# A change to a kernel

A Trainium2 kernel in Tile for eight cores. Each change is traced through the code before it is run; then its result is given, and at the end why.

## The inputs

From the reference program:

~~~python
D_MODEL = 1024
BATCH = 1
SEQ = 256
DEPTH = 2
HEAD_DIM = 64
N_ATTN_HEADS = 8
N_SGU_GROUPS = 8
ATTN_WIDTH = N_ATTN_HEADS * HEAD_DIM
SGU_WIDTH = N_SGU_GROUPS * HEAD_DIM
MIX_WIDTH = ATTN_WIDTH + SGU_WIDTH
IN_COLS = 3 * ATTN_WIDTH + N_ATTN_HEADS + 2 * SGU_WIDTH
Q_BLOCK = 128
CHUNK = 128
D_FF_DENSE = 2816
N_EXPERTS = 8
TOP_K = 2
D_FF_EXPERT = 3584
N_MOD = 6
EPS = 1e-6
N_DENSE = (DEPTH + 1) // 2
N_MOE = DEPTH // 2
kernel_name = "hybrid_fox_sgu_moe_block"
_drawn_inputs = setup_float32
def setup_float32(seed: int = 0) -> dict:
    key = jax.random.key(0)
    ks = jax.random.split(key, 24)
    f32 = jnp.float32
    D = D_MODEL
    def nrm(k, shape, scale):
        return jax.random.normal(k, shape, f32) * scale
    def gain(k, shape):
        return 1.0 + 0.02 * jax.random.normal(k, shape, f32)
    return {
        "x": jax.random.normal(ks[0], (BATCH, SEQ, D), f32),
        "c": jax.random.normal(ks[1], (BATCH, D), f32),
        "w_ada": nrm(ks[2], (DEPTH, D, N_MOD * D), 0.1 * D ** -0.5),
        "b_ada": nrm(ks[3], (DEPTH, N_MOD * D), 0.01),
        "g_pre_mix": gain(ks[4], (DEPTH, D)),
        "g_post_mix": gain(ks[5], (DEPTH, D)),
        "g_pre_ffn": gain(ks[6], (DEPTH, D)),
        "g_post_ffn": gain(ks[7], (DEPTH, D)),
        "w_in": nrm(ks[8], (DEPTH, D, IN_COLS), D ** -0.5),
        "b_forget": jax.random.uniform(ks[9], (DEPTH, N_ATTN_HEADS), f32, 1.0, 5.0),
        "g_v": gain(ks[10], (DEPTH, SGU_WIDTH)),
        "w_spatial": nrm(ks[11], (DEPTH, N_SGU_GROUPS, CHUNK, CHUNK), 0.5 * CHUNK ** -0.5),
        "b_spatial": 1.0 + nrm(ks[12], (DEPTH, N_SGU_GROUPS, CHUNK), 0.1),
        "g_out_attn": gain(ks[13], (DEPTH, ATTN_WIDTH)),
        "g_out_sgu": gain(ks[14], (DEPTH, SGU_WIDTH)),
        "w_out": nrm(ks[15], (DEPTH, MIX_WIDTH, D), MIX_WIDTH ** -0.5),
        "w_gate_up_dense": nrm(ks[16], (N_DENSE, D, 2 * D_FF_DENSE), D ** -0.5),
        "w_down_dense": nrm(ks[17], (N_DENSE, D_FF_DENSE, D), D_FF_DENSE ** -0.5),
        "w_router": nrm(ks[18], (N_MOE, D, N_EXPERTS), D ** -0.5),
        "w_gate_up_exp": nrm(ks[19], (N_MOE, N_EXPERTS, D, 2 * D_FF_EXPERT), D ** -0.5),
        "w_down_exp": nrm(ks[20], (N_MOE, N_EXPERTS, D_FF_EXPERT, D), D_FF_EXPERT ** -0.5),
    }
def setup_float32(seed=0):
    import zlib
    import numpy as np
    out = dict(_drawn_inputs(seed))
    spreads = {}
    factors = {'g_v': 2.96}
    for name, (base, spread) in spreads.items():
        noise = np.random.default_rng([zlib.crc32(name.encode()), seed]).standard_normal(out[name].shape)
        drawn = base * np.exp(spread * noise) if base else spread * noise
        out[name] = __import__('jax').numpy.asarray(drawn.astype(out[name].dtype))
    for name, factor in factors.items():
        out[name] = (out[name] * factor).astype(out[name].dtype)
    return out
def setup_inputs():
    return {k: jnp.asarray(v).astype(jnp.bfloat16) for k, v in setup_float32(0).items()}
~~~

## The kernel

This version passes the check below.

~~~python
from concourse import mybir, bass
from concourse.masks import make_identity
A = ("core_a", "core_b", "hbm")
BF = mybir.dt.bfloat16
F16 = mybir.dt.float16
F32 = mybir.dt.float32
U32 = mybir.dt.uint32
ACT = mybir.ActivationFunctionType
OP = mybir.AluOpType
AX = mybir.AxisListType
EPS = 1e-6
RG = [list(range(8))]
LNEXP = "natural_log_exp_and_others"
GELU = "gelu_apprx_tanh_and_others"
SILU = "silu_and_others"
GC = 0.044715
GS = 2 * 0.7978845608028654
def input_shard_spec():
    return {
        "b_forget": (None, A),
        "g_v": (None, A),
        "w_spatial": (None, A, None, None),
        "b_spatial": (None, A, None),
        "g_out_attn": (None, A),
        "g_out_sgu": (None, A),
        "w_down_dense": (None, A, None),
        "w_gate_up_exp": (None, "core_a", None, None),
        "w_down_exp": (None, "core_a", ("core_b", "hbm"), None),
    }
def kernel(tc, ins, outs):
    nc = tc.nc
    out = outs[0]
    pid = nc.sync.partition_id()
    quarter = nc.sync.snap(pid % 4)
    vquad = nc.vector.snap(nc.vector.partition_id() // 4)
    with (
        tc.manual_schedule(engines={mybir.EngineType.Activation}),
        tc.sbuf_pool(name="const", bufs=1) as cp,
        tc.sbuf_pool(name="wk", bufs=1) as wk,
        tc.sbuf_pool(name="moe", bufs=2) as mp,
        tc.psum_pool(name="ps", bufs=8) as pp,
    ):
        def psum(shape, dt=F32):
            return pp.tile(shape, dt, name="ps", tag="ps")
        epst = cp.tile([128, 1], F32, name="epst")
        nc.vector.memset(epst[:], EPS)
        def table(name):
            nc.scalar.preload_act_table_set(name)
        def rsqrt(dst, src, scale):
            nc.scalar.activation(dst, src, ACT.Ln, scale=scale, bias=epst[:])
            nc.scalar.activation(dst, dst, ACT.Exp, scale=-0.5)
        queue = []
        def enqueue(dst, srcv):
            queue.append((dst, srcv))
        def release(n, after=None):
            for _ in range(n):
                if not queue:
                    return
                dst, srcv = queue.pop(0)
                if callable(dst):
                    dst = dst()
                d = nc.sync.dma_start(out=dst, in_=srcv)
                if after is not None:
                    tc.add_manual_dep(d.ins, after.ins.name,
                                      mybir.DependencyInfo(mybir.DependencyClass.Sync, mybir.DependencyReason.DATA))
        cstk = cp.tile([8, 128], BF, name="cstk")
        nc.sync.dma_start(out=cstk[:], in_=ins["c"].rearrange("o (k p) -> (o k) p", p=128))
        stk = cp.tile([96, 128], BF, name="stk")
        for i, g in enumerate(["g_pre_mix", "g_post_mix", "g_pre_ffn", "g_post_ffn"]):
            nc.scalar.dma_start(out=stk[16 * i:16 * i + 16, :], in_=ins[g].rearrange("l (k p) -> (l k) p", p=128))
        for r0, n, l, o, st in ((64, 2, 0, 0, 256), (66, 4, 0, 2048, 512), (70, 6, 1, 0, 768)):
            nc.sync.dma_start(out=stk[r0:r0 + n, :],
                              in_=ins["b_ada"][l][bass.ds(pid * st + o, st)].rearrange("(k p) -> k p", p=128))
        nc.scalar.dma_start(out=stk[76:78, 0:64], in_=ins["g_out_attn"][:, :])
        nc.scalar.dma_start(out=stk[76:78, 64:128], in_=ins["g_out_sgu"][:, :])
        nc.scalar.dma_start(out=stk[78:80, 0:64], in_=ins["g_v"][:, :])
        nc.scalar.dma_start(out=stk[78:80, 64:128], in_=ins["g_v"][:, :])
        bfg = cp.tile([128, 2], BF, name="bfg")
        nc.scalar.dma_start(out=bfg[:], in_=ins["b_forget"].rearrange("l o -> (l o)").partition_broadcast(128))
        bsb = cp.tile([128, 2, 128], BF, name="bsb")
        nc.scalar.dma_start(out=bsb[:], in_=ins["b_spatial"].rearrange("l g t -> (l g) t").partition_broadcast(128))
        xnat = wk.tile([128, 2, 1024], BF, name="xnat", tag="xnat")
        nc.sync.dma_start(out=xnat[:], in_=ins["x"][0].rearrange("(b p) d -> p b d", p=128))
        adasrc = [ins["w_ada"][l].rearrange("(k p) f -> p k f", p=128) for l in range(2)]
        wa0a = wk.tile([128, 8, 256], BF, name="wa0a", tag="ed1")
        nc.sync.dma_start(out=wa0a[:], in_=adasrc[0][:, :, bass.ds(pid * 256, 256)])
        wsp = cp.tile([128, 2, 128], BF, name="wsp")
        nc.scalar.dma_start(out=wsp[:], in_=ins["w_spatial"].rearrange("l g t s -> t (l g) s"))
        def mixer_w(l):
            wn = wk.tile([128, 8, 132], BF, name=f"wn{l}", tag="wn")
            wt = wk.tile([128, 8, 192], BF, name=f"wt{l}", tag="wt")
            wo = wk.tile([128, 1024], BF, name=f"wo{l}", tag="wo")
            s = ins["w_in"][l].rearrange("(k p) f -> p k f", p=128)
            for dst, o in ((wn[:, :, 0:64], 1024), (wn[:, :, 64:128], 2056)):
                enqueue(dst, s[:, :, bass.ds(pid * 64 + o, 64)])
            enqueue(wn[:, :, 128:129], s[:, :, bass.ds(pid + 1536, 1)])
            for dst, o in ((wt[:, :, 0:64], 0), (wt[:, :, 64:128], 1544), (wt[:, :, 128:192], 512)):
                enqueue(dst, s[:, :, bass.ds(pid * 64 + o, 64)])
            enqueue(wo[0:64, :], ins["w_out"][l][bass.ds(pid * 64, 64), :])
            enqueue(wo[64:128, :], ins["w_out"][l][bass.ds(pid * 64 + 512, 64), :])
            return wn, wt, wo
        mw = [mixer_w(0), None]
        release(3)
        xo_nat = wk.tile([32, 1024], BF, name="xo_nat", tag="xo_nat")
        nc.sync.dma_start(out=xo_nat[:], in_=ins["x"][0][bass.ds(pid * 32, 32), :])
        wa0b = wk.tile([128, 8, 512], BF, name="wa0b", tag="eg0")
        for h in range(2):
            enqueue(wa0b[:, 4 * h:4 * h + 4, :], adasrc[0][:, 4 * h:4 * h + 4, bass.ds(pid * 512 + 2048, 512)])
        wdg = [wk.tile([128, 8, 352], BF, name=f"wdg{w}", tag=("eg1", "ed2")[w]) for w in range(2)]
        gsrc = ins["w_gate_up_dense"][0].rearrange("(k p) f -> p k f", p=128)
        for w in range(2):
            enqueue(wdg[w][:], gsrc[:, :, bass.ds(pid * 352 + 2816 * w, 352)])
        wdd = wk.tile([128, 3, 1024], BF, name="wdd", tag="oh")
        dsrc = ins["w_down_dense"][0]
        enqueue(wdd[:, 0:2, :], dsrc[0:256, :].rearrange("(c p) d -> p c d", p=128))
        enqueue(wdd[0:96, 2, :], dsrc[256:352, :])
        wa1 = wk.tile([128, 8, 768], BF, name="wa1", tag="eg2")
        for h in range(4):
            enqueue(wa1[:, 2 * h:2 * h + 2, :], adasrc[1][:, 2 * h:2 * h + 2, bass.ds(pid * 768, 768)])
        mw[1] = mixer_w(1)
        wr_b = cp.tile([128, 8, 8], BF, name="wr_b")
        enqueue(wr_b[:], ins["w_router"][0].rearrange("(k p) e -> p k e", p=128))
        FG = ((0, 2), (2, 2), (4, 3))
        ew = {}
        def expert_loads(e, pool):
            s1 = ins["w_gate_up_exp"][0][e].rearrange("(k p) f -> p k f", p=128)
            s2 = ins["w_down_exp"][0][e].rearrange("(c p) d -> p c d", p=128)
            def tiles(g, cn):
                def f():
                    if (e, g) not in ew:
                        ew[e, g] = (pool.tile([128, 8, 2, cn * 128], BF, name=f"eg{g}", tag=f"eg{g}"),
                                    pool.tile([128, cn, 1024], BF, name=f"ed{g}", tag=f"ed{g}"))
                    return ew[e, g]
                return f
            for g, (c0, cn) in enumerate(FG):
                tl = tiles(g, cn)
                for w in range(2):
                    enqueue(lambda tl=tl, w=w: tl()[0][:, :, w, :],
                            s1[:, :, bass.ds(quarter * 896 + (w * 3584 + c0 * 128), cn * 128)])
                enqueue(lambda tl=tl: tl()[1][:], s2[:, c0:c0 + cn, :])
        expert_loads(0, mp)
        expert_loads(1, mp)
        expert_loads(2, wk)
        expert_loads(3, mp)
        table(SILU)
        id32 = cp.tile([128, 128], F32, name="id32")
        make_identity(nc, id32[:])
        idb = cp.tile([128, 128], BF, name="idb")
        nc.vector.tensor_copy(idb[:], id32[:])
        idh = cp.tile([128, 128], F16, name="idh")
        nc.vector.tensor_copy(idh[:], id32[:])
        onesb = cp.tile([128, 128], BF, name="onesb")
        nc.vector.memset(onesb[:], 1.0)
        ones64 = cp.tile([128, 128], BF, name="ones64")
        nc.vector.memset(ones64[:], 1.0 / 64)
        onesh = cp.tile([128, 128], F16, name="onesh")
        nc.vector.memset(onesh[:], 1.0)
        uo = cp.tile([128, 256], F32, name="uo")
        nc.gpsimd.memset(uo[:], 1.0)
        nc.gpsimd.affine_select(out=uo[:, 0:128], in_=uo[:, 0:128], pattern=[[1, 128]], compare_op=OP.is_ge,
                                fill=0.0, base=0, channel_multiplier=-1)
        uh = cp.tile([128, 128], F16, name="uh")
        nc.vector.tensor_copy(uh[:], uo[:, 0:128])
        cb32 = wk.tile([128, 256], F32, name="cb32", tag="hfa")
        nc.gpsimd.memset(cb32[:], 0.0)
        nc.gpsimd.affine_select(out=cb32[:, 128:256], in_=cb32[:, 128:256], pattern=[[-1, 128]], compare_op=OP.is_ge,
                                fill=-1.0e30, base=0, channel_multiplier=1)
        cbb = cp.tile([128, 256], BF, name="cbb")
        nc.vector.tensor_copy(cbb[:], cb32[:])
        iot = cp.tile([128, 128], F32, name="iot")
        nc.gpsimd.iota(iot[:], pattern=[[1, 128]], base=0, channel_multiplier=0, allow_small_or_imprecise_dtypes=True)
        shf = cp.tile([32, 224], F16, name="shf")
        nc.vector.memset(shf[:], 0.0)
        nc.vector.tensor_copy(shf[:, 96:128], id32[0:32, 0:32])
        pc8 = psum([128, 8], BF)
        nc.tensor.transpose(pc8[:], cstk[:], idb[0:8, 0:8])
        csil = cp.tile([128, 8], F32, name="csil")
        nc.scalar.activation(csil[:], pc8[:], ACT.Silu)
        table(LNEXP)
        chl = cp.tile([128, 8, 2], F16, name="chl")
        nc.vector.tensor_copy(chl[:, :, 0], csil[:])
        nc.vector.tensor_tensor(chl[:, :, 1], csil[:], chl[:, :, 0], op=OP.subtract)
        def mod_part(name, w, n, pcol):
            pm = psum([128, n, 2])
            for j in range(n):
                for k in range(8):
                    nc.tensor.matmul(pm[:, j, :], lhsT=w[:, k, j * 128:(j + 1) * 128], rhs=chl[:, k, :],
                                     start=(k == 0), stop=(k == 7))
            mm = cp.tile([128, n], F32, name=f"mm{name}")
            nc.vector.tensor_reduce(mm[:], pm[:], axis=AX.X, op=OP.add)
            fin = nc.vector.tensor_tensor(mm[:], mm[:], PT[:, pcol:pcol + n], op=OP.add)
            ma = cp.tile([128, 8, n], F32, name=f"ma{name}")
            with tc.collective(replica_groups=RG, shared_outs=[ma[:]], sems=1) as cc:
                inc = cc.remote_dma_broadcast_einops(ma[:], mm[:], remote_sem=cc.sems[0], repeat="R p j -> S p R j")
                cc.wait_inc(cc.sems[0], inc, acquire=[ma[:]])
            return ma[:].rearrange("p r j -> p (r j)"), fin
        pT = psum([128, 80], BF)
        nc.tensor.transpose(pT[:], stk[0:80, :], idb[0:80, 0:80])
        PT = cp.tile([128, 80], F32, name="PT")
        nc.vector.tensor_copy(PT[:], pT[:])
        def gain(which, l):
            return PT[:, 16 * which + 8 * l:16 * which + 8 * l + 8]
        def affine(name, which, l, sc):
            t = cp.tile([128, 8], F32, name=name)
            nc.vector.scalar_tensor_tensor(t[:], sc, 1.0, gain(which, l), op0=OP.add, op1=OP.mult)
            return t[:]
        ss = wk.tile([128, 2], F32, name="ss")
        xsq = wk.tile([128, 2, 1024], BF, name="xsq", tag="hT")
        nc.scalar.activation(xsq[:, 0, :], xnat[:, 0, :], ACT.Square, accum_out=ss[:, 0:1])
        nc.vector.scalar_tensor_tensor(xsq[:, 1, :], xnat[:, 1, :], 1.0, xnat[:, 1, :], op0=OP.mult, op1=OP.mult,
                                       accum_out=ss[:, 1:2])
        xr = wk.tile([128, 2], F32, name="xr")
        rsqrt(xr[:], ss[:], 1.0 / 1024)
        ma, fin = mod_part("0a", wa0a, 2, 64)
        release(5, fin)
        dg = wk.tile([128, 2, 2, 128], F16, name="dg", tag="part0")
        for b in range(2):
            nc.vector.tensor_scalar(dg[:, b, 0, :], id32[:], xr[:, b:b + 1], None, op0=OP.mult)
            nc.vector.scalar_tensor_tensor(dg[:, b, 1, :], id32[:], xr[:, b:b + 1], dg[:, b, 0, :],
                                           op0=OP.mult, op1=OP.subtract)
        xs = wk.tile([128, 8, 256], F32, name="xs", tag="oh")
        for k in range(8):
            pk = psum([128, 256])
            for b in range(2):
                for w in range(2):
                    nc.tensor.matmul(pk[:, b * 128:(b + 1) * 128], lhsT=xnat[:, b, k * 128:(k + 1) * 128],
                                     rhs=dg[:, b, w, :], start=(w == 0), stop=(w == 1))
            if k % 2:
                nc.vector.tensor_copy(xs[:, k, :], pk[:])
            else:
                nc.scalar.copy(xs[:, k, :], pk[:])
        table(GELU)
        bfg32 = cp.tile([128, 2], F32, name="bfg32")
        nc.vector.tensor_scalar(bfg32[:], bfg[:], -1.0, None, op0=OP.mult)
        wspT = []
        for l in range(2):
            pw = psum([128, 128], BF)
            nc.tensor.transpose(pw[:], wsp[:, l, :], idb[:])
            t = cp.tile([128, 128], BF, name=f"wspT{l}")
            nc.vector.tensor_tensor(t[:], pw[:], uo[:, 0:128], op=OP.mult)
            wspT.append(t)
        X = cp.tile([128, 8, 32], F32, name="X")
        px = psum([128, 8, 32], BF)
        for k in range(8):
            nc.tensor.transpose(px[:, k, :], xo_nat[:, k * 128:(k + 1) * 128], idb[0:32, 0:32])
        nc.vector.tensor_copy(X[:], px[:])
        def bc_t(v):
            return v.unsqueeze(2).broadcast_to([128, 8, 32])
        def bc_k(v):
            return v.unsqueeze(1).broadcast_to([128, 8, 32])
        def v8(ap):
            return ap.rearrange("p (k t) -> p k t", k=8)
        def rstd(src, tag):
            sq = wk.tile([128, 8, 32], BF, name="sq", tag="sq")
            nc.scalar.activation(sq[:], src, ACT.Square)
            pr = psum([128, 32])
            for k in range(8):
                nc.tensor.matmul(pr[:], lhsT=onesb[:], rhs=sq[:, k, :], start=(k == 0), stop=(k == 7))
            r = wk.tile([128, 32], F32, name="rs", tag=tag)
            rsqrt(r[:], pr[:], 1.0 / 1024)
            return bc_k(r[:])
        def post(y, G):
            rb = rstd(y, "rpost")
            t1 = wk.tile([128, 8, 32], F32, name="t1", tag="t1")
            nc.vector.tensor_tensor(t1[:], y, bc_t(G), op=OP.mult)
            nc.vector.tensor_tensor(t1[:], t1[:], rb, op=OP.mult)
            nc.vector.tensor_tensor(X[:], X[:], t1[:], op=OP.add)
        def pre(A_, B_, dst):
            rb = rstd(X[:], "rpre")
            t2 = wk.tile([128, 8, 32], F32, name="t2", tag="t2")
            nc.vector.tensor_tensor(t2[:], X[:], bc_t(A_), op=OP.mult)
            nc.vector.tensor_tensor(t2[:], t2[:], rb, op=OP.mult)
            return nc.vector.tensor_tensor(dst, t2[:], bc_t(B_), op=OP.add)
        def gather_h(hs, tag):
            hT = wk.tile([128, 8, 256], F16, name="hT", tag=tag)
            with tc.collective(replica_groups=RG, shared_outs=[hT[:]], sems=1) as cc:
                inc = cc.remote_dma_broadcast_einops(hT[:], hs[:], remote_sem=cc.sems[0], repeat="R p e -> S p R e")
                cc.wait_inc(cc.sems[0], inc, acquire=[hT[:]])
            return hT
        def reduce_sum(rc):
            py = psum([128, 256])
            for r in range(8):
                nc.tensor.matmul(py[:], lhsT=idh[:], rhs=rc[:, r, 0:256], start=(r == 0), stop=(r == 7))
            return py
        def exchange(part):
            rc = wk.tile([128, 8, 256], F16, name="rc", tag="rcA")
            with tc.collective(replica_groups=RG, shared_outs=[rc[:]], sems=1) as cc:
                inc = cc.remote_dma_broadcast_einops(rc[:], part[:], remote_sem=cc.sems[0],
                                                     rearrange="R p S e -> S p R e")
                cc.wait_inc(cc.sems[0], inc, acquire=[rc[:]])
            return reduce_sum(rc)
        def evac(k, part, po):
            dst = part[:, :, k * 32:(k + 1) * 32]
            srcv = po[:].rearrange("p (s t) -> p s t", s=8)
            if k % 2 == 0:
                return nc.scalar.copy(dst, srcv)
            return nc.vector.tensor_copy(dst, srcv)
        def mixer(l, hk, htok, rel):
            wn, wt, wo = mw[l]
            zb = [psum([128, 132]) for _ in range(2)]
            for k in range(8):
                for b in range(2):
                    nc.tensor.matmul(zb[b][:, 0:129], lhsT=htok(k, b), rhs=wn[:, k, 0:129], start=(k == 0), stop=(k == 7))
            pqu = psum([128, 256])
            for k in range(8):
                nc.tensor.matmul(pqu[:], lhsT=wt[:, k, 0:128], rhs=hk(k), start=(k == 0), stop=(k == 7))
            pkk = psum([64, 256])
            for k in range(8):
                nc.tensor.matmul(pkk[:], lhsT=wt[:, k, 128:192], rhs=hk(k), start=(k == 0), stop=(k == 7))
            svn = wk.tile([128, 2, 64], F32, name="svn", tag="svn")
            st = wk.tile([128, 4], F32, name="st", tag="st")
            scr = wk.tile([128, 64], F32, name="scr", tag="scr")
            fx = wk.tile([128, 2], F32, name="fx", tag="fx")
            v = wk.tile([128, 2, 64], F16, name="v", tag="v")
            for b in range(2):
                nc.scalar.activation(svn[:, b, :], zb[b][:, 64:128], ACT.Gelu_apprx_tanh, accum_out=st[:, b:b + 1])
                fin = nc.vector.scalar_tensor_tensor(scr[:], svn[:, b, :], 1.0, svn[:, b, :], op0=OP.mult, op1=OP.mult,
                                                     accum_out=st[:, 2 + b:3 + b])
            stg = wk.tile([128, 8, 4], F32, name="stg", tag="stg")
            with tc.collective(replica_groups=RG, shared_outs=[stg[:]], sems=1) as cc:
                inc = cc.remote_dma_broadcast_einops(stg[:], st[:], remote_sem=cc.sems[0], repeat="R p e -> S p R e")
                cc.wait_inc(cc.sems[0], inc, acquire=[stg[:]])
            release(rel[0], fin)
            table(LNEXP)
            for b in range(2):
                nc.vector.tensor_scalar(fx[:, b:b + 1], zb[b][:, 128:129], -1.0, bfg32[:, l:l + 1], op0=OP.mult, op1=OP.add)
            fa = wk.tile([128, 2], F32, name="fa", tag="fa")
            nc.vector.scalar_tensor_tensor(fa[:], fx[:], -1.0, fx[:], op0=OP.mult, op1=OP.min)
            nc.scalar.activation(fa[:], fa[:], ACT.Exp)
            nc.scalar.activation(fa[:], fa[:], ACT.Ln, bias=1.0)
            nl = wk.tile([128, 2], F32, name="nl", tag="nl")
            nc.vector.scalar_tensor_tensor(nl[:], fx[:], 0.0, fa[:], op0=OP.max, op1=OP.add)
            nlb = wk.tile([128, 2, 128], F32, name="nlb", tag="nlb")
            nc.vector.tensor_copy(nlb[:], nl[:].unsqueeze(2).broadcast_to([128, 2, 128]))
            qT = wk.tile([64, 256], F16, name="qT", tag="qT")
            nc.vector.tensor_scalar(qT[:], pqu[0:64, :], 0.125, None, op0=OP.mult)
            kT = wk.tile([64, 256], F16, name="kT", tag="kT")
            nc.vector.tensor_copy(kT[:], pkk[:])
            for b in range(2):
                nc.vector.tensor_copy(v[:, b, :], zb[b][:, 0:64])
            H = slice(64, 128)
            ua = wk.tile([128, 256], F32, name="ua", tag="ua")
            uu = wk.tile([128, 256], F32, name="uu", tag="uu")
            nc.scalar.copy(uu[H, :], pqu[H, :])
            nc.gpsimd.tensor_tensor(ua[H, :], uu[H, :], uu[H, :], op=OP.mult)
            nc.gpsimd.tensor_scalar(ua[H, :], ua[H, :], 1.0 / GC, None, op0=OP.add)
            nc.gpsimd.tensor_tensor(ua[H, :], ua[H, :], uu[H, :], op=OP.mult)
            pO = psum([64, 256])
            P, rs = [], []
            for b in range(2):
                n = 128 * (b + 1)
                pS = psum([128, 256])
                nc.tensor.matmul(pS[:, 0:n], lhsT=idb[:], rhs=cbb[:, 256 - n:256], start=True, stop=False)
                nc.tensor.matmul(pS[:, 0:n], lhsT=qT[:, b * 128:(b + 1) * 128], rhs=kT[:, 0:n], start=False, stop=False)
                if b == 1:
                    nc.tensor.matmul(pS[:, 128:256], lhsT=nlb[:, 1, :], rhs=uo[:, 0:128], start=False, stop=False,
                                     skip_group_check=True)
                nc.tensor.matmul(pS[:, 0:n], lhsT=nlb[:, 0, :], rhs=uo[:, 0:n], start=False, stop=True)
                mx = wk.tile([128, 1], F32, name="mx", tag=f"mx{b}")
                nc.vector.tensor_reduce(mx[:], pS[:, 0:n], axis=AX.X, op=OP.max, negate=True)
                P.append(wk.tile([128, 256], F16, name="P", tag=f"P{b}"))
                rs.append(wk.tile([128, 1], F32, name="rsum", tag=f"rsum{b}"))
                nc.scalar.activation(P[b][:, 0:n], pS[:, 0:n], ACT.Exp, bias=mx[:], accum_out=rs[b][:])
            nc.scalar.activation(ua[H, :], ua[H, :], ACT.Exp, scale=-GS * GC)
            for b in range(2):
                n = 128 * (b + 1)
                nc.vector.reciprocal(rs[b][:], rs[b][:])
                dq = wk.tile([128, 128], F16, name="dq", tag=f"dq{b}")
                nc.vector.tensor_scalar(dq[:], idh[:], rs[b][:], None, op0=OP.mult)
                pPT = psum([128, 256])
                for c in range(b + 1):
                    nc.tensor.matmul(pPT[:, c * 128:(c + 1) * 128], lhsT=P[b][:, c * 128:(c + 1) * 128], rhs=dq[:],
                                     start=True, stop=True)
                PTs = wk.tile([128, 256], F16, name="PTs", tag=f"PTs{b}")
                nc.vector.tensor_copy(PTs[:, 0:n], pPT[:, 0:n])
                for c in range(b + 1):
                    nc.tensor.matmul(pO[:, b * 128:(b + 1) * 128], lhsT=v[:, c, :], rhs=PTs[:, c * 128:(c + 1) * 128],
                                     start=(c == 0), stop=(c == b))
            mT = wk.tile([128, 256], F16, name="mT", tag="mT")
            sqm = wk.tile([128, 256], BF, name="sqm", tag="sqm")
            nc.vector.tensor_scalar(mT[0:64, :], pO[:], PT[0:64, 76 + l:77 + l], None, op0=OP.mult)
            nc.scalar.activation(sqm[0:64, :], pO[:], ACT.Square)
            stf = wk.tile([128, 4], F32, name="stf", tag="stf")
            nc.vector.tensor_reduce(stf[:], stg[:].rearrange("p r e -> p e r"), axis=AX.X, op=OP.add)
            mean = wk.tile([128, 2], F32, name="mean", tag="mean")
            nc.vector.tensor_scalar(mean[:], stf[:, 0:2], 1.0 / 512, None, op0=OP.mult)
            var = wk.tile([128, 2], F32, name="var", tag="var")
            nc.vector.tensor_tensor(var[:], mean[:], mean[:], op=OP.mult)
            nc.vector.scalar_tensor_tensor(var[:], stf[:, 2:4], 1.0 / 512, var[:], op0=OP.mult, op1=OP.subtract)
            nc.vector.tensor_scalar(var[:], var[:], 0.0, None, op0=OP.max)
            rsqrt(var[:], var[:], 1.0)
            sv = wk.tile([128, 2, 128], F16, name="sv", tag="sv")
            nc.gpsimd.memset(sv[:, :, 0:64], 0.0)
            for b in range(2):
                nc.vector.tensor_scalar(sv[:, b, 64:128], svn[:, b, :], mean[:, b:b + 1], var[:, b:b + 1],
                                        op0=OP.subtract, op1=OP.mult)
            pM = psum([128, 2, 128])
            for b in range(2):
                nc.tensor.matmul(pM[:, b, :], lhsT=sv[:, b, :], rhs=wspT[l][:], start=True, stop=True)
            nc.gpsimd.tensor_scalar(ua[H, :], ua[H, :], 1.0, None, op0=OP.add)
            nc.vector.reciprocal(ua[H, :], ua[H, :])
            nc.gpsimd.tensor_tensor(uu[H, :], uu[H, :], ua[H, :], op=OP.mult)
            ms = wk.tile([128, 2, 128], F32, name="ms", tag="ms")
            nc.vector.scalar_tensor_tensor(ms[H], pM[H], PT[H, 78 + l:79 + l], bsb[H, l:l + 1, :].broadcast_to([64, 2, 128]),
                                           op0=OP.mult, op1=OP.add)
            nc.vector.tensor_tensor(ms[H], ms[H], uu[H, :].rearrange("p (b t) -> p b t", b=2), op=OP.mult)
            msf = ms[:].rearrange("p b t -> p (b t)")
            nc.scalar.activation(sqm[H, :], msf[H, :], ACT.Square)
            nc.vector.tensor_scalar(mT[H, :], msf[H, :], PT[H, 76 + l:77 + l], None, op0=OP.mult)
            parts = [wk.tile([128, 8, 288], F16, name=f"part{i}", tag=f"part{i}") for i in range(2)]
            rcs = [wk.tile([128, 8, 288], F16, name=f"rc{i}", tag=f"rc{'AS'[i]}") for i in range(2)]
            with tc.collective(replica_groups=RG, shared_outs=[rcs[0][:], rcs[1][:]], sems=2) as cc:
                incs = []
                for i in range(2):
                    R = slice(64 * i, 64 * i + 64)
                    for k in range(9):
                        po = psum([128, 256])
                        if k == 0:
                            nc.tensor.matmul(po[:], lhsT=ones64[R, :], rhs=sqm[R, :], start=True, stop=True)
                            nc.vector.tensor_copy(parts[i][:, :, 256:288].bitcast(BF),
                                                  po[:].rearrange("p (s t) -> p s t", s=8))
                        else:
                            nc.tensor.matmul(po[:], lhsT=wo[R, (k - 1) * 128:k * 128], rhs=mT[R, :], start=True, stop=True)
                            fin = evac(k - 1, parts[i], po)
                    incs.append(cc.remote_dma_broadcast_einops(rcs[i][:], parts[i][:], remote_sem=cc.sems[i],
                                                               rearrange="R p S e -> S p R e"))
                    release(rel[1 + i], fin)
                for i in range(2):
                    cc.wait_inc(cc.sems[i], incs[i], acquire=[rcs[i][:]])
            ys = []
            for i in range(2):
                pst = psum([128, 32])
                for r in range(8):
                    nc.tensor.matmul(pst[:], lhsT=idb[:], rhs=rcs[i][:, r, 256:288].bitcast(BF), start=(r == 0), stop=(r == 7))
                py = reduce_sum(rcs[i])
                rr = wk.tile([128, 32], F32, name="rr", tag=f"rr{i}")
                rsqrt(rr[:], pst[:], 1.0 / 8)
                y = wk.tile([128, 8, 32], F32, name="y", tag=f"y{i}")
                nc.vector.tensor_tensor(y[:], v8(py[:]), bc_k(rr[:]), op=OP.mult)
                ys.append(y)
            nc.vector.tensor_tensor(ys[0][:], ys[0][:], ys[1][:], op=OP.add)
            return ys[0]
        A0 = affine("A0", 0, 0, ma[:, 8:16])
        h0 = wk.tile([128, 8, 256], F16, name="h0", tag="hk")
        for k in range(8):
            if k % 2 == 0:
                nc.vector.tensor_scalar(h0[:, k, :], xs[:, k, :], A0[:, k:k + 1], ma[:, k:k + 1], op0=OP.mult, op1=OP.add)
            else:
                nc.scalar.activation(h0[:, k, :], xs[:, k, :], ACT.Identity, scale=A0[:, k:k + 1], bias=ma[:, k:k + 1])
        y = mixer(0, lambda k: h0[:, k, :], lambda k, b: h0[:, k, b * 128:(b + 1) * 128], (2, 1, 3))
        mb, _ = mod_part("0b", wa0b, 4, 66)
        G0 = affine("G0", 1, 0, mb[:, 0:8])
        Af0 = affine("Af0", 2, 0, mb[:, 16:24])
        Gf0 = affine("Gf0", 3, 0, mb[:, 24:32])
        post(y[:], G0)
        hs = wk.tile([128, 256], F16, name="hs", tag="hs")
        fin = pre(Af0, mb[:, 8:16], v8(hs[:]))
        hT = gather_h(hs, "hT")
        release(13, fin)
        table(SILU)
        fa_ = wk.tile([128, 3, 256], F16, name="fact")
        for c, cn in enumerate((128, 128, 96)):
            pgu = psum([128, 2, 256])
            for w in range(2):
                for k in range(8):
                    nc.tensor.matmul(pgu[0:cn, w, :], lhsT=wdg[w][:, k, c * 128:c * 128 + cn],
                                     rhs=hT[:, :, k * 32:(k + 1) * 32], start=(k == 0), stop=(k == 7))
            sg = wk.tile([128, 256], F32, name="sg", tag="sg", bufs=2)
            nc.scalar.activation(sg[0:cn, :], pgu[0:cn, 0, :], ACT.Silu)
            nc.vector.tensor_tensor(fa_[0:cn, c, :], sg[0:cn, :], pgu[0:cn, 1, :], op=OP.mult)
        part = wk.tile([128, 8, 256], F16, name="part", tag="part0")
        for k in range(8):
            po = psum([128, 256])
            for c, cn in enumerate((128, 128, 96)):
                nc.tensor.matmul(po[:], lhsT=wdd[0:cn, c, k * 128:(k + 1) * 128], rhs=fa_[0:cn, c, :],
                                 start=(c == 0), stop=(c == 2))
            fin = evac(k, part, po)
        table(LNEXP)
        py = exchange(part)
        release(3, fin)
        m1, _ = mod_part("1", wa1, 6, 70)
        A1, G1, Af1, Gf1 = (affine(f"{n}1", w, 1, m1[:, o:o + 8])
                            for n, w, o in (("A", 0, 8), ("G", 1, 16), ("Af", 2, 32), ("Gf", 3, 40)))
        post(v8(py[:]), Gf0)
        hs = wk.tile([128, 256], F16, name="hs", tag="hs")
        fin = pre(A1, m1[:, 0:8], v8(hs[:]))
        table(GELU)
        hT1 = gather_h(hs, "hT")
        release(1, fin)
        hk1 = wk.tile([128, 8, 256], F16, name="hk1", tag="hk")
        for k in range(8):
            eng = (nc.vector, nc.gpsimd)[k % 2]
            eng.tensor_copy(hk1[:, k, :].rearrange("p (r t) -> p r t", r=8), hT1[:, :, k * 32:(k + 1) * 32])
        y = mixer(1, lambda k: hk1[:, k, :], lambda k, b: hk1[:, k, b * 128:(b + 1) * 128], (2, 1, 2))
        post(y[:], G1)
        wr = cp.tile([128, 8, 8], F32, name="wr")
        nc.gpsimd.tensor_copy(wr[:], wr_b[:])
        hf = wk.tile([128, 8, 32], F32, name="hfa", tag="hfa")
        fin = pre(Af1, m1[:, 24:32], hf[:])
        hs = wk.tile([128, 256], F16, name="hs", tag="hs")
        nc.scalar.copy(v8(hs[:]), hf[:])
        hTg = gather_h(hs, "hT")
        release(2, fin)
        pl = psum([32, 8])
        for k in range(8):
            nc.tensor.matmul(pl[:], lhsT=hf[:, k, :], rhs=wr[:, k, :], start=(k == 0), stop=(k == 7))
        lg = wk.tile([32, 8], F32, name="lg")
        nc.vector.tensor_copy(lg[:], pl[:])
        tv = wk.tile([32, 8], F32, name="tv")
        ti = wk.tile([32, 8], U32, name="ti")
        nc.vector.max_with_indices(tv[:], ti[:], lg[:])
        tif = wk.tile([32, 8], F32, name="tif")
        nc.vector.tensor_copy(tif[:], ti[:])
        gw = wk.tile([32, 2], F32, name="gw")
        nc.vector.tensor_tensor(gw[:, 1:2], tv[:, 1:2], tv[:, 0:1], op=OP.subtract)
        nc.scalar.activation(gw[:, 1:2], gw[:, 1:2], ACT.Exp)
        table(SILU)
        nc.vector.tensor_scalar(gw[:, 0:1], gw[:, 1:2], 1.0, None, op0=OP.add)
        nc.vector.reciprocal(gw[:, 0:1], gw[:, 0:1])
        nc.vector.tensor_tensor(gw[:, 1:2], gw[:, 1:2], gw[:, 0:1], op=OP.mult)
        ga = wk.tile([32, 2, 8], F32, name="ga")
        for i in range(2):
            nc.vector.tensor_scalar(ga[:, i, :], iot[0:32, 0:8], tif[:, i:i + 1], gw[:, i:i + 1],
                                    op0=OP.is_equal, op1=OP.mult)
        gt = wk.tile([32, 8], F16, name="gt")
        fin = nc.vector.tensor_tensor(gt[:], ga[:, 0, :], ga[:, 1, :], op=OP.add)
        gtg = wk.tile([32, 8, 8], F16, name="gtg")
        with tc.collective(replica_groups=RG, shared_outs=[gtg[:]], sems=1) as cc:
            inc = cc.remote_dma_broadcast_einops(gtg[:], gt[:], remote_sem=cc.sems[0], repeat="R p e -> S p R e")
            cc.wait_inc(cc.sems[0], inc, acquire=[gtg[:]])
        release(99, fin)
        hnat = wk.tile([128, 2, 1024], F16, name="hnat", tag="xnat")
        hkT = wk.tile([128, 8, 256], F16, name="hk1", tag="hk")
        for k in range(8):
            eng = (nc.vector, nc.gpsimd)[k % 2]
            eng.tensor_copy(hkT[:, k, :].rearrange("p (r t) -> p r t", r=8), hTg[:, :, k * 32:(k + 1) * 32])
        for b in range(2):
            ph = psum([128, 1024], F16)
            for k in range(8):
                nc.tensor.transpose(ph[:, k * 128:(k + 1) * 128], hkT[:, k, b * 128:(b + 1) * 128], idh[:])
            nc.vector.tensor_copy(hnat[:, b, 0:512], ph[:, 0:512])
            nc.scalar.copy(hnat[:, b, 512:1024], ph[:, 512:1024])
        pg = psum([128, 2, 8])
        for b in range(2):
            for i in range(4):
                nc.tensor.matmul(pg[:, b, :], lhsT=shf[:, 96 - 32 * i:224 - 32 * i], rhs=gtg[:, 4 * b + i, :],
                                 start=(i == 0), stop=(i == 3))
        gn = wk.tile([128, 2, 8], F32, name="gn")
        nc.vector.tensor_copy(gn[:], pg[:])
        gq = wk.tile([128, 2, 4], F32, name="gq")
        nc.vector.tensor_copy(gq[:], gn[:, :, bass.ds(vquad * 4, 4)])
        mk = wk.tile([128, 2, 4], F32, name="mk")
        nc.vector.tensor_scalar(mk[:], gq[:], 0.0, None, op0=OP.is_gt)
        mkh = wk.tile([128, 2, 4], F16, name="mkh")
        nc.vector.tensor_copy(mkh[:], mk[:])
        pc = psum([128, 2, 4])
        nc.tensor.matmul(pc[:, 0, :], lhsT=uh[:], rhs=mkh[:, 0, :], start=True, stop=True)
        nc.tensor.matmul(pc[:, 1, :], lhsT=onesh[:], rhs=mkh[:, 0, :], start=True, stop=False)
        nc.tensor.matmul(pc[:, 1, :], lhsT=uh[:], rhs=mkh[:, 1, :], start=False, stop=True)
        sl = wk.tile([128, 2, 4], F32, name="sl")
        nc.vector.tensor_tensor(sl[:], pc[:], mk[:], op=OP.mult)
        nc.vector.tensor_scalar(sl[:], sl[:], -1.0, None, op0=OP.add)
        ohg = wk.tile([128, 2, 2, 4, 128], F16, name="ohg", tag="oh")
        oh, og = ohg[:, 0], ohg[:, 1]
        for b in range(2):
            for e in range(4):
                nc.vector.tensor_scalar(oh[:, b, e, :], iot[:], sl[:, b, e:e + 1], None, op0=OP.is_equal)
                nc.gpsimd.tensor_scalar(og[:, b, e, :], iot[:], sl[:, b, e:e + 1], gq[:, b, e:e + 1],
                                        op0=OP.is_equal, op1=OP.mult)
        xe = [wk.tile([128, 8, 2, 128], F16, name=f"xe{i}", tag=("part1", "rcS")[i]) for i in range(2)]
        for k in range(8):
            pe_ = psum([128, 512])
            for b in range(2):
                nc.tensor.matmul(pe_[:], lhsT=hnat[:, b, k * 128:(k + 1) * 128], rhs=oh[:, b, :, :], start=(b == 0), stop=(b == 1))
            pv = pe_[:].rearrange("p (e s) -> p e s", e=4)
            nc.vector.tensor_copy(xe[0][:, k], pv[:, 0:2])
            nc.scalar.copy(xe[1][:, k], pv[:, 2:4])
        G = wk.tile([128, 4, 256], F16, name="G")
        for e in range(4):
            pG = psum([128, 256], F16)
            for b in range(2):
                nc.tensor.transpose(pG[:, b * 128:(b + 1) * 128], og[:, b, e, :], idh[:])
            nc.vector.tensor_copy(G[:, e, :], pG[:])
        ye = [wk.tile([128, 1024], F16, name=f"ye{e}", tag=("wn", "wo", "wt", "xo_nat")[e]) for e in range(4)]
        for e in range(4):
            py = [psum([128, 512]) for _ in range(2)]
            for g, (c0, cn) in enumerate(FG):
                t1, t2 = ew[e, g]
                for c in range(cn):
                    pgu = psum([128, 2, 128])
                    for w in range(2):
                        for k in range(8):
                            nc.tensor.matmul(pgu[:, w, :], lhsT=t1[:, k, w, c * 128:(c + 1) * 128], rhs=xe[e // 2][:, k, e % 2, :],
                                             start=(k == 0), stop=(k == 7))
                    sg = wk.tile([128, 128], F32, name="sge", tag="sge", bufs=2)
                    nc.scalar.activation(sg[:], pgu[:, 0, :], ACT.Silu)
                    ac = wk.tile([128, 128], F16, name="ac", tag="ac", bufs=2)
                    nc.vector.tensor_tensor(ac[:], sg[:], pgu[:, 1, :], op=OP.mult)
                    for d in range(2):
                        nc.tensor.matmul(py[d][:], lhsT=ac[:], rhs=t2[:, c, d * 512:(d + 1) * 512],
                                         start=(c0 + c == 0), stop=(c0 + c == 6))
            nc.vector.tensor_copy(ye[e][:, 0:512], py[0][:])
            nc.scalar.copy(ye[e][:, 512:1024], py[1][:])
        part = wk.tile([128, 8, 256], F16, name="part", tag="part0")
        for k in range(8):
            po = psum([128, 256])
            for e in range(4):
                nc.tensor.matmul(po[:], lhsT=ye[e][:, k * 128:(k + 1) * 128], rhs=G[:, e, :], start=(e == 0), stop=(e == 3))
            evac(k, part, po)
        table(LNEXP)
        py = exchange(part)
        post(v8(py[:]), Gf1)
        xb = wk.tile([128, 8, 32], BF, name="xb")
        nc.vector.tensor_copy(xb[:], X[:])
        pt = psum([32, 1024], BF)
        for k in range(8):
            nc.tensor.transpose(pt[:, k * 128:(k + 1) * 128], xb[:, k, :], idb[:])
        on = wk.tile([32, 1024], BF, name="on", tag="G")
        nc.vector.tensor_copy(on[:, 0:512], pt[:, 0:512])
        nc.scalar.copy(on[:, 512:1024], pt[:, 512:1024])
        oa = [wk.tile([32, 8, 512], BF, name=f"oa{i}", tag=("oh", "eg0")[i]) for i in range(2)]
        oh_ = out[0].rearrange("(r p) d -> p r d", p=32)
        with tc.collective(replica_groups=RG, shared_outs=[oa[0][:], oa[1][:]], sems=2) as cc:
            incs = [cc.remote_dma_broadcast_einops(oa[i][:], on[:, 512 * i:512 * i + 512], remote_sem=cc.sems[i],
                                                   repeat="R p e -> S p R e") for i in range(2)]
            for i in range(2):
                cc.wait_inc(cc.sems[i], incs[i], acquire=[oa[i][:]])
        for i in range(2):
            (nc.sync, nc.scalar)[i].dma_start(out=oh_[:, :, 512 * i:512 * i + 512], in_=oa[i][:])
~~~

## The check

Each version is built for the chip and then run in the instruction-level simulator with its race detector on. The run must end, and the outputs must be finite and agree with the reference within bounds. A version can fail by a data race, a semaphore race, a deadlock, NaN or inf, wrong values, a read of memory that it has not written, or a refusal by the build. The simulator fills memory that was never written with NaN and refuses most reads of bytes that still belong to an earlier tile. Tile gives a tile its slot at its first write; tiles of one tag take their slots in the order in which the code first writes them, while other ready work may be reordered; a deadlock over slots is found when the kernel is built. The race detector takes semaphore waits and drains, with what follows from them, as order. Queue order serves between TensorE's matmuls and transposes, except in the row-tile case below; on another engine it does not order a compute instruction's write after an earlier compute instruction's read, whatever the distance. It also counts as data races, when nothing orders them, two engines on one PSUM bank and 32-partition quadrant, reads included; two matmuls from different row tiles of one tiling mode into one bank and quadrant; and two Pool instructions in which different Q7 cores both read or both write the same 16 partitions, the cores being counted from each operand's start partition. A wait on an engine's compute instruction covers its earlier compute instructions. Most reads of SBUF or PSUM bytes last written under another tensor's name are refused, padding included.

## Change 1, to the kernel above

~~~diff
--- before.py
+++ after.py
@@ -159,8 +159,9 @@
         nc.gpsimd.memset(uo[:], 1.0)
         nc.gpsimd.affine_select(out=uo[:, 0:128], in_=uo[:, 0:128], pattern=[[1, 128]], compare_op=OP.is_ge,
                                 fill=0.0, base=0, channel_multiplier=-1)
-        uh = cp.tile([128, 128], F16, name="uh")
-        nc.vector.tensor_copy(uh[:], uo[:, 0:128])
+        uoh = cp.tile([128, 256], F16, name="uoh")
+        nc.vector.tensor_copy(uoh[:], uo[:])
+        uh = uoh[:, 0:128]
         cb32 = wk.tile([128, 256], F32, name="cb32", tag="hfa")
         nc.gpsimd.memset(cb32[:], 0.0)
         nc.gpsimd.affine_select(out=cb32[:, 128:256], in_=cb32[:, 128:256], pattern=[[-1, 128]], compare_op=OP.is_ge,
@@ -330,8 +331,10 @@
             nc.scalar.activation(fa[:], fa[:], ACT.Ln, bias=1.0)
             nl = wk.tile([128, 2], F32, name="nl", tag="nl")
             nc.vector.scalar_tensor_tensor(nl[:], fx[:], 0.0, fa[:], op0=OP.max, op1=OP.add)
-            nlb = wk.tile([128, 2, 128], F32, name="nlb", tag="nlb")
-            nc.vector.tensor_copy(nlb[:], nl[:].unsqueeze(2).broadcast_to([128, 2, 128]))
+            nlh = wk.tile([128, 2], F16, name="nlh", tag="nlh")
+            nc.vector.tensor_copy(nlh[:], nl[:])
+            nll = wk.tile([128, 2], F16, name="nll", tag="nll")
+            nc.vector.tensor_tensor(nll[:], nl[:], nlh[:], op=OP.subtract)
             qT = wk.tile([64, 256], F16, name="qT", tag="qT")
             nc.vector.tensor_scalar(qT[:], pqu[0:64, :], 0.125, None, op0=OP.mult)
             kT = wk.tile([64, 256], F16, name="kT", tag="kT")
@@ -352,10 +355,12 @@
                 pS = psum([128, 256])
                 nc.tensor.matmul(pS[:, 0:n], lhsT=idb[:], rhs=cbb[:, 256 - n:256], start=True, stop=False)
                 nc.tensor.matmul(pS[:, 0:n], lhsT=qT[:, b * 128:(b + 1) * 128], rhs=kT[:, 0:n], start=False, stop=False)
-                if b == 1:
-                    nc.tensor.matmul(pS[:, 128:256], lhsT=nlb[:, 1, :], rhs=uo[:, 0:128], start=False, stop=False,
-                                     skip_group_check=True)
-                nc.tensor.matmul(pS[:, 0:n], lhsT=nlb[:, 0, :], rhs=uo[:, 0:n], start=False, stop=True)
+                for w, t in enumerate((nlh, nll)):
+                    if b == 1:
+                        nc.tensor.matmul(pS[:, 128:256], lhsT=t[:, 1:2].broadcast_to([128, 128]), rhs=uoh[:, 0:128],
+                                         start=False, stop=False, skip_group_check=True)
+                    nc.tensor.matmul(pS[:, 0:n], lhsT=t[:, 0:1].broadcast_to([128, 128]), rhs=uoh[:, 0:n],
+                                     start=False, stop=(w == 1))
                 mx = wk.tile([128, 1], F32, name="mx", tag=f"mx{b}")
                 nc.vector.tensor_reduce(mx[:], pS[:, 0:n], axis=AX.X, op=OP.max, negate=True)
                 P.append(wk.tile([128, 256], F16, name="P", tag=f"P{b}"))
@@ -487,11 +492,8 @@
         table(GELU)
         hT1 = gather_h(hs, "hT")
         release(1, fin)
-        hk1 = wk.tile([128, 8, 256], F16, name="hk1", tag="hk")
-        for k in range(8):
-            eng = (nc.vector, nc.gpsimd)[k % 2]
-            eng.tensor_copy(hk1[:, k, :].rearrange("p (r t) -> p r t", r=8), hT1[:, :, k * 32:(k + 1) * 32])
-        y = mixer(1, lambda k: hk1[:, k, :], lambda k, b: hk1[:, k, b * 128:(b + 1) * 128], (2, 1, 2))
+        h4 = hT1[:].rearrange("p r (k t) -> p k r t", k=8)
+        y = mixer(1, lambda k: h4[:, k], lambda k, b: h4[:, k, 4 * b:4 * b + 4], (2, 1, 2))
         post(y[:], G1)
         wr = cp.tile([128, 8, 8], F32, name="wr")
         nc.gpsimd.tensor_copy(wr[:], wr_b[:])
~~~

### Trace

1. The hunks, in order.
   - Constants: `uh` (F16, [128,128]) becomes `uoh` (F16, [128,256]), copied from all of `uo`. `uh` is now the view `uoh[:, 0:128]`.
   - Mixer statistics: `nlb` (F32, [128,2,128], tag `nlb`) is removed. `nlh` and `nll` (F16, [128,2], own tags) are added.
   - Score matmuls: the fp32 bias matmuls into `pS` become two passes over `(nlh, nll)`, with a stationary broadcast from one column and `uoh` as moving operand.
   - Layer 1: the eight copies into `hk1` (tag `hk`) are removed, and the mixer reads `hT1` (tag `hT`) through the view `h4`.

2. Who writes `uoh` before it is read? `nc.gpsimd.memset(uo[:], 1.0)` fills 256 columns, and `affine_select` then rewrites columns 0:128 to 1 where the column is at least the partition, else 0. The copy reads both halves, so `uoh` holds the triangle followed by ones, all exact in F16. The Pool-to-Vector edge on `uo` comes from Tile, as it did for the old half copy. `wspT` still reads the F32 `uo`. The routing matmuls use `lhsT=uh[:]`; indexing a view again is what `oh[:, b, e, :]` does on `ohg[:, 0]`. The bytes are the same triangle.

3. Does the F16 pair keep the value? `nl` is max(fx,0)+log(1+exp(-|fx|)), nonnegative and of ordinary size. `nlh` rounds it to 11 significant bits. `nll` is the F32 difference rounded to F16: the pattern of `chl[:, :, 0]` and `chl[:, :, 1]`. For nl = 3, `nlh` is off by at most about 0.001, and the residue keeps about 11 further bits. For nl = 1e-4 the residue falls among F16 subnormals, with absolute error near 3e-8; over 256 tokens that is below 1e-5 in a score. Even a flush of values below 6e-5 would cost at most about 0.016 over all tokens. Accuracy holds well against the F16 products around it.

4. Order of those writes: `nl` is written on Vector, then `nlh`, then the subtract reads both, with `nll` as fresh output. Each is a tracked Vector dependency; the Trainium skill (VectorE page) warns that queue order alone does not make a read-after-write safe, and here Tile emits the waits. In layer 1 the tags `nlh` and `nll` are reused after layer 0's matmuls have read them, and the tile release covers those reads.

5. Score accumulation for b=0, n=128. The `idb` matmul has `start=True` over columns 0:128; q·k adds; `nlh[:, 0]` times `uoh[:, 0:128]` adds with `stop=False`; `nll[:, 0]` adds with `stop=True`. Output row i, column s receives the sum over p of nl[p]·U[p,s], independent of i, as with the old broadcast `nlb[:, 0, :]`.

6. For b=1, n=256. The start matmul writes all 256 columns. For w=0, `nlh[:, 1]` goes to 128:256 against the triangle, then `nlh[:, 0]` to 0:256 against triangle plus ones. For w=1 the same follows with `nll`, and only the last one has `stop=True`. Could a partial write clear the group? Each has `start=False`; the Trainium skill (PSUM page) says a matmul without `first_mm` adds where the bit is set, and the first matmul has set all 256 columns. All matmuls use 128 rows at one tile position, so TensorE order serves. The 128:256 calls keep `skip_group_check=True`.

7. Is a broadcast stationary operand legal? `t[:, 1:2].broadcast_to([128, 128])` has partitions from dim 0 and a free step of 0 with count 128. The start offset of 2 bytes is a multiple of the F16 size. The Trainium skill's tensor engine page allows fast weight load for column steps from -1,023 to 1,024, and 0 is inside. Both operands are 16-bit F16, SBUF-resident. `bsb[H, l:l+1, :].broadcast_to` already expands a size-one dimension. The loop names `w` and `t` are locals of `mixer` and hide nothing used later.

8. Index check for `h4`: `hT1` is [128, 8 ranks, 256], with inner index k*32+t, since `hs` was written through `v8`. The view has steps 32 for k, 256 for r, 1 for t. `h4[:, k]` is [128,8,32], the same element set as `hT[:, :, k * 32:(k + 1) * 32]`, which the dense block already streams into a flat 256-column output. Column r*32+t is token r*32+t. For b=1, ranks 4..7 give tokens 128..255. For k=0, k=3 and k=7 the inner offsets are 0, 96 and 224, ending at 256, in bounds.

9. The stationary form `h4[:, k, 4*b:4*b+4]` is [128,4,32]: 128 columns, two free dims with steps 256 and 1. It matches 128 output partitions of `zb[b][:, 0:129]`. Is a two-level free pattern refused for weights? Operands carry step/count pairs up to four dimensions, every step stays in the row, and the partition dim is dim 0. The load spans four runs of 32 columns. The printed lines have no earlier multi-run `lhsT`, so a builder that demands one flat run remains a residual risk; the Trainium skill does not say there is such a demand.

10. What waits went with the removed copies? They read `hT1` on Vector and Pool; now TensorE reads it, after `acquire=[hT[:]]` makes it a written tile for Tile. `hT1` now lives to the end of the projection matmuls. The next writer of tag `hT` is `hTg`, in program order after the whole mixer, as a shared output of a collective; `hT1` itself followed `hT` of the dense block, which was also read by TensorE. No cycle appears: mixer 1 never needs `hTg`.

11. Tag `hk` now goes from `h0` to `hkT`, whose first write follows the layer 0 matmul reads. Every byte of `hkT` is written by its own eight copies before the transposes. Pool loses instructions only. Space: `uoh` grows by 256 bytes and `nlb` frees 1024, more than the two tiny tiles take.

12. Weighing: values, order and lifetimes all close. The riskiest new access is the strided stationary read `h4[:, k, 4 * b:4 * b + 4]`; its bytes are ordered by `cc.wait_inc(..., acquire=[hT[:]])`, and its pattern is expressible. The broadcast weights come next and fit the stated step range. The forecast is that the version should pass, with a build refusal of an operand pattern as the main remaining chance.

Verdict before the run: it passes the check (chance of passing: 87 in 100).

### Result

The version was refused by the build.

~~~text
AssertionError: matmul: the stationary operand (lhsT) lowers to [[2048, 128], [256, 4], [1, 32]], which must be a [K, M] pattern with exactly one free dimension (got 3 dims including the partition dim); slice or rearrange lhsT so its free dims merge (the compiler back end: "RHS AP can only have one free dimension")
~~~

## Why change 1 failed

Another version passed the same check. Against the failing version:

~~~diff
--- before.py
+++ after.py
@@ -488,12 +488,12 @@
                             for n, w, o in (("A", 0, 8), ("G", 1, 16), ("Af", 2, 32), ("Gf", 3, 40)))
         post(v8(py[:]), Gf0)
         hs = wk.tile([128, 256], F16, name="hs", tag="hs")
-        fin = pre(A1, m1[:, 0:8], v8(hs[:]))
+        fin = pre(A1, m1[:, 0:8], hs[:].rearrange("p (t k) -> p k t", k=8))
         table(GELU)
         hT1 = gather_h(hs, "hT")
         release(1, fin)
-        h4 = hT1[:].rearrange("p r (k t) -> p k r t", k=8)
-        y = mixer(1, lambda k: h4[:, k], lambda k, b: h4[:, k, 4 * b:4 * b + 4], (2, 1, 2))
+        h4 = hT1[:].rearrange("p r (t k) -> p k (r t)", k=8)
+        y = mixer(1, lambda k: h4[:, k], lambda k, b: h4[:, k, 128 * b:128 * b + 128], (2, 1, 2))
         post(y[:], G1)
         wr = cp.tile([128, 8, 8], F32, name="wr")
         nc.gpsimd.tensor_copy(wr[:], wr_b[:])
~~~

The refused operand is the stationary one that layer 1 passes to the mixer. `h4 = hT1[:].rearrange("p r (k t) -> p k r t", k=8)` keeps the rank and token dims apart. `h4[:, k, 4 * b:4 * b + 4]` is then [128, 4, 32], and `lhsT=htok(k, b)` in the `zb` matmuls receives it.

The tile is [128, 8, 256], so a partition row is 2048 elements and a rank step is 256. The pattern lowers to `[[2048, 128], [256, 4], [1, 32]]`. Two free dims merge only if the outer step equals inner step times inner count; 1 × 32 is 32, not 256. The message states the rule: lhsT must be a [K, M] pattern with exactly one free dimension.

The repair stores tokens outermost. `hs[:].rearrange("p (t k) -> p k t", k=8)` puts element (k, t) at t*8+k. The new view `"p r (t k) -> p k (r t)"` has token step 8 and rank step 256 = 32 × 8, so 256 tokens form one run of step 8. The slice `128 * b:128 * b + 128` is one free dim of 128. Both changed places are needed, and this cures the fault: the same values reach the array in a pattern the operand allows.

On a chip. The build refuses this version, so no program exists and nothing reaches a chip.

The trace in hindsight. Step 9 went wrong. It asked whether "a two-level free pattern" is refused for weights and answered it with "Operands carry step/count pairs up to four dimensions". That is the general operand layout, applied to the stationary operand without a check of its own. The step did write down the deciding facts, steps 256 and 1 with counts 4 and 32, and noted that no passing `lhsT` has several runs. Step 12 repeated that the pattern "is expressible". Step 6 has a smaller slip: not all of its matmuls use 128 rows, since `qT` and `kT` have 64 partitions and the q·k matmul uses 64; that matmul is unchanged from the kernel that passes, so the result does not turn on it.

The printed code pointed the other way. The dense block streams `hT[:, :, k * 32:(k + 1) * 32]` only as `rhs`, while layer 1 first copied into `hk1`, whose slice `hk1[:, k, b * 128:(b + 1) * 128]` is one run. The PSUM and SBUF pages do not state the one-free-dim rule; the message does. The tensor page's weight-load row speaks of a single column step, a hint.

Step 7's broadcast weights, a single free dim of step 0, also stand in the version that passed, and so do the other parts of the change.

To carry over. When a change drops a repacking copy and feeds a gathered tile straight to a matmul, compute the step and count of each free dim of `lhsT` and check that they merge into one; a multi-run view accepted as `rhs` does not show that it is accepted as `lhsT`.
